# A change to a kernel

A Trainium2 kernel in raw Bass. Each change is traced through the code before it is run; then its result is given, and at the end why.

## The inputs

From the reference program:

~~~python
D_MODEL = 1024
BATCH = 1
SEQ = 512
DEPTH = 2
N_MIXERS = 2
N_A_LAYERS = (DEPTH + N_MIXERS - 1) // N_MIXERS
N_B_LAYERS = DEPTH // N_MIXERS
SSM_EXPAND = 2
D_INNER = SSM_EXPAND * D_MODEL
HEAD_DIM = 64
N_HEADS = D_INNER // HEAD_DIM
N_GROUPS = 4
HEADS_PER_GROUP = N_HEADS // N_GROUPS
D_STATE = 128
SSM_CONV = 4
CONV_DIM = D_INNER + 2 * N_GROUPS * D_STATE
D_IN_PROJ = 2 * D_INNER + 2 * N_GROUPS * D_STATE + N_HEADS
CHUNK = 128
DT_MIN = 0.001
DT_MAX = 0.1
CONV_KERNEL = 31
D_FF = -(-8 * D_MODEL // (3 * 256)) * 256
EPS = 1e-5
DEPTH_2 = 1
A_Q_HEADS = 8
A_KV_HEADS = 2
A_GROUP = A_Q_HEADS // A_KV_HEADS
WINDOW = 128
BLOCK = 128
B_HEADS = 4
B_VDIM = 2 * HEAD_DIM
A_WIDTH = A_Q_HEADS * HEAD_DIM
B_WIDTH = B_HEADS * B_VDIM
D_FF_2 = 256 * ((8 * D_MODEL // 3 + 255) // 256)
ROPE_THETA = 10000.0
EPS_2 = 1e-6
N_MOD = 9
NEG = -1e30
IN_COLS = sum(SPLIT_SIZES)
SPLIT_POINTS = tuple(int(v) for v in np.cumsum(SPLIT_SIZES)[:-1])
_drawn_inputs = setup_inputs
def setup_inputs(seed=0):
    out = dict(first_inputs(seed))
    for name, value in second_inputs(seed + 1).items():
        if name != "x":
            out[name + "_2"] = value
    return out
def setup_inputs(seed=0):
    import zlib
    import numpy as np
    out = dict(_drawn_inputs(seed))
    spreads = {}
    factors = {'cv_norm': 2.712,
     'cv_b_pw1': 6.397,
     'cv_dw_b': 3.545,
     'cv_ln_b': 6.996,
     'cv_b_pw2': 4.243,
     'b_mod_2': 3.29,
     'norm_ffn1_2': 8.0,
     'norm_mix_2': 8.0,
     'qn_a_2': 8.0,
     'kn_a_2': 22.417,
     'sink_a_2': 8.0,
     'qn_b_2': 8.0,
     'kn_b_2': 8.0,
     'lam_q1_2': 64.0,
     'lam_k1_2': 64.0,
     'lam_q2_2': 8.0,
     'lam_k2_2': 8.0,
     'subln_b_2': 64.0,
     'norm_ffn2_2': 24.181}
    for name, (base, spread) in spreads.items():
        noise = np.random.default_rng([zlib.crc32(name.encode()), seed]).standard_normal(out[name].shape)
        drawn = base * np.exp(spread * noise) if base else spread * noise
        out[name] = __import__('jax').numpy.asarray(drawn.astype(out[name].dtype))
    for name, factor in factors.items():
        out[name] = (out[name] * factor).astype(out[name].dtype)
    return out
~~~

## The kernel

This version passes the check below. Parts that the changes do not touch are left out, as marked.

~~~python
from contextlib import ExitStack
import numpy as np
import concourse.bass as bass
from concourse import mybir
F32 = mybir.dt.float32
F32R = mybir.dt.float32r
I32 = mybir.dt.int32
ACT = mybir.ActivationFunctionType
ALU = mybir.AluOpType
AX = mybir.AxisListType
MUL, ADD, SUB, MAX, MIN = ALU.mult, ALU.add, ALU.subtract, ALU.max, ALU.min
P = 128
T = 512
NT = 8
FF = 22
CT = 8
NRAW, NSPL = 2, 4
# ... lines 18 to 26 stand in the diff
       ("ffn_norm", 16), ("final_norm", 8), ("b_mod", 72), ("norm_ffn1", 8), ("norm_mix", 8),
       ("norm_ffn2", 8), ("qn_a", 1), ("kn_a", 1), ("qn_b", 1), ("kn_b", 1), ("subln", 1), ("sink", 8)]
VOFF = {}
NV = 0
# ... lines 31 to 33 left out
CST = [("ident", 128), ("mask01", 128), ("ones", 1), ("invf", 1), ("eps", 3)]
# ... lines 35 to 41 left out
NM = 0
# ... lines 43 to 45 left out
def constants():
# ... lines 47 to 52 left out
    cst[:, 257] = np.tile(inv.astype(np.float32), 4)
    cst[:, 258], cst[:, 259], cst[:, 260] = EPS, EPS2, EPS * EPS2
    mix = np.zeros((128, NM), np.float32)
    mix[:, 0:2] = (i[:, None] // 64) == np.arange(2)[None, :]
    rot = np.zeros((128, 128), np.float32)
# ... lines 58 to 61 left out
            rot[m - 32, m] = 1.0
    mix[:, 2:130] = rot
    band = np.zeros((128, 384), np.float32)
    band[:, 0:128] = np.where(i[None, :] >= i[:, None], 0.0, -1e30)
# ... lines 66 to 76 stand in the diff
    yield from (("b", 0, 0), ("c", 0, 0), ("dt", 0, 0), ("u", 0, 0), ("z", 0, 0), ("A", 0, 0), ("u", 0, 1), ("dec", 0, 0),
                ("u", 0, 2), ("z", 0, 1), ("B", 0, 0), ("u", 0, 3), ("z", 0, 2), ("C", 0, 0), ("z", 0, 3), ("D", 0, 0),
                ("b", 1, 0), ("E", 0, 0), ("c", 1, 0), ("E", 0, 1), ("u", 1, 0), ("E", 0, 2),
                ("u", 1, 1), ("E", 0, 3), ("F", 0, 0), ("u", 1, 2), ("A", 1, 0), ("H", 0, 0),
                ("u", 1, 3), ("I", 0, 0))
    for g in (1, 2):
        yield from (("z", g, 0), ("B", g, 0), ("z", g, 1), ("C", g, 0), ("z", g, 2), ("D", g, 0), ("z", g, 3),
# ... lines 84 to 146 left out
    def at(self, *key):
        if self.known is None:
            return None, 0
        name, n = self.known[key]
        return self.sems[name], n
# ... lines 152 to 169 left out
    def wait_ge(self, sem, value):
        if value > 0 and value > self.passed.get(id(sem), 0):
            self.passed[id(sem)] = value
            self.e.wait_ge(sem, value)
def build(nc, dram, steps):
    at, noted = steps.at, steps.noted
    stream = []
    with ExitStack() as ctx:
# ... lines 178 to 207 left out
        ident, mask01 = cst[:, 0:128], cst[:, 128:256]
        one = cst[:, 256:257]
# ... lines 210 to 215 left out
        def V(name, j=0):
            return vec[:, VOFF[name] + j:VOFF[name] + j + 1]
        def Vs(name, j, n):
            return vec[:, VOFF[name] + j:VOFF[name] + j + n]
# ... lines 220 to 222 left out
        def ps(*key):
            return banks[noted("bank", *key)][:, :]
        def cols(a, j):
# ... lines 226 to 229 left out
        def alloc(n):
            a = place[0]
            place[0] += n
            assert place[0] <= NA, (place[0], NA)
            return arena[:, a:a + n]
# ... lines 235 to 237 left out
        a0 = place[0]
# ... lines 239 to 246 left out
        de = [alloc(T) for _ in range(4)]
        acs = alloc(P)
        tokv = alloc(3 * P).rearrange("p (k c n) -> p k c n", k=3, c=4)
        eT = alloc(P).rearrange("p (c n) -> p c n", c=4)
        smallv = alloc(8)
        sel_f = alloc(32)
        place[0] = 0
        ff_t = [alloc(T) for _ in range(4)]
        mod_ring = [alloc(P * NT) for _ in range(3)]
        silu_t = alloc(P * NT)
        crow = arena[:, NA - P * NT:NA]
        place[0] = 0
# ... lines 259 to 270 stand in the diff
        qkb = [[alloc(T) for _ in range(3)] for _ in range(2)]
        sa = [alloc(T) for _ in range(NT)]
        aT = alloc(4 * T)
        tx = [alloc(T) for _ in range(3)]
        gb = tx[0:2] + qa + qkb[0][0:2]
        eB = [alloc(T) for _ in range(2)]
        eA = [alloc(3 * P), acc0, tmp[3]]
# ... lines 278 to 316 left out
        HV = {"mamba": 1, "f0": 5, "conv": 11, "f1": 12, "final": 18, "f2": 19, "mix": 25, "f3": 26}
# ... lines 318 to 321 left out
                "s4": (17, None, 0), "s5": (24, None, 0), "s6": (25, None, 0)}
        BEFORE = {"s0": None, "s1": ("sum", "z", 15), "s2": ("sum", "up", 0, FF - 1), "s3": ("sum", "pw", 0, 7)}
        ACC_BEFORE = {"s1": ("sum", "gq", 3), "s2": ("sum", "s1", "f"), "s3": ("sum", "s2", "f"), "s4": ("sum", "s3", "f"),
# ... lines 325 to 331 stand in the diff
            return 8 * (hd % 4) + 2 * qb + hd // 4
        def unit_of(u):
            return u // 8 + 4 * (u % 2), u // 2 % 4
# ... lines 335 to 360 left out
        def pe_program(e):
# ... lines 362 to 368 left out
            def bank(key, of):
                if of is ANY and steps.known:
                    turn.setdefault(of, -1)
                    b = turn[of] = min(ALL, key=let_go)
                else:
                    n = turn[of] = turn.get(of, -1) + 1
                    b = (of or ALL)[n % len(of or ALL)]
                if b in holds:
                    w.wait_ge(*at("free", *holds[b]))
                holds[b] = key
                steps.note(("bank", *key), b)
                return banks[b][:, :]
            def weights(tile):
                c, j = divmod(len(stream), CT)
                stream.append(tile)
                if c == 0 and j == 0:
                    w.wait_ge(*at("split", 0, "half"))
                if j == (4 if c == 0 else 0):
                    w.wait_ge(*at("split", c))
                s = c % NSPL
                return WH[:, s, j * P:(j + 1) * P], WL[:, s, j * P:(j + 1) * P], c, j == CT - 1
            def linear(keys, tiles, slots, ready, of, between=None):
                bs = [bank(k, o) for k, o in zip(keys, of if isinstance(of, list) else [of] * len(keys))]
                for i, x in enumerate(slots):
                    if between:
                        between(i)
                    for key, b, t in zip(keys, bs, tiles):
                        wh, wl, c, ends = weights(t[i])
                        w.wait_ge(*at(*ready(i)))
                        e.matmul(b, wh, XH[:, x, :], start=i == 0, stop=False)
                        e.matmul(b, wh, XL[:, x, :], start=False, stop=False)
                        p = e.matmul(b, wl, XH[:, x, :], start=False, stop=i == len(slots) - 1)
                        marks = [("used", c)] if ends else []
# ... lines 402 to 405 left out
                            p.then_inc(*did(*marks))
            X8 = list(range(8))
            ALL = tuple(range(8))
# ... lines 409 to 416 stand in the diff
                w.wait_ge(*at("acc", s, 6))
                token_sums(b, acc0, one, True, False)
                if second:
                    b2 = bank((s, "f2"), of)
                    w.wait_ge(*at("acc2", s, 6))
                    token_sums(b2, rs[1], one, True, False)
                w.wait_ge(*at("sq", s, 7))
                token_sums(b, tmp[3], one, False, True).then_inc(*did(("sum", s, "f")))
                if second:
                    w.wait_ge(*at("sq2", s, 7))
                    token_sums(b2, tmp[1], one, False, True).then_inc(*did(("sum", s, "f2")))
# ... lines 428 to 439 left out
            def mamba():
# ... lines 441 to 470 left out
                for what, g, i in mamba_order():
# ... lines 472 to 534 left out
                    elif what == "H":
                        b = bank(("gq", g), ANY)
                        w.wait_ge(*at("gacc", g, 3))
                        token_sums(b, acc0, one, True, True).then_inc(*did(("sum", "gq", g)))
# ... lines 539 to 544 left out
            def ffn(n):
                gate, up, down = ffn_tiles(n)
# ... lines 547 to 576 left out
                if n == 1:
                    bank(("acc", "s4"), (0,))
                    bank(("acc2", "s4"), (1,))
                    back(len(GROUPS) - 1, (2, 3, 4, 5, 6, 7))
                else:
                    back(len(GROUPS) - 1)
            def final_norm():
                sum_of("s4", ALL, True)
                w.wait_ge(*at("rstd", "s4b"))
                spread(("s4", "w2"), small("s4b"), ALL)
            def conformer():
                def x_at(i):
# ... lines 589 to 610 stand in the diff
                w.wait_ge(*at("rstd", "s2"))
                spread(("s2", "w"), small("s2"), CB)
                for i in range(2, NT):
                    linear([("pw", 0, 8 + i)], [pw1(8 + i)], X8, x_at, CB)
                    linear([("pw", 0, i)], [pw1(i)], X8, x_at, XB if i < IN_PSUM else CB)
                def squares_of(i):
                    w.wait_ge(*at("csq", i))
                    token_sums(var, tmp[i % 4], one, i == 0, i == NT - 1).then_inc(
                        *did(("vs", i), *((("sum", "var", 0),) if i == NT - 1 else ())))
                def mean_of(i):
                    w.wait_ge(*at("cen", i))
# ... lines 622 to 647 stand in the diff
                w.wait_ge(*at("var"))
                for n in range(2):
                    bank(("t", n), XB)
                spread(("vw", 0), small("var"), CB)
                def y_at(i):
                    return "x", "cv", i
                def pw2(m):
                    return column("cv_w_pw2", 0, m)
                linear([("p2", m) for m in range(4)], [pw2(m) for m in range(4)], list(range(8, 16)), y_at, CB)
                for m in range(4, NT):
                    linear([("p2", m)], [pw2(m)], list(range(8, 16)), y_at, CB)
            def mixer():
# ... lines 660 to 674 left out
                for what, n, i in mixer_order():
# ... lines 676 to 680 left out
                    elif what in ("k1", "q1"):
                        b = bank(("tf", n, i), ANY)
                        w.wait_ge(*at("sqr", n, i))
                        token_sums(b, tmp[SQ[n, i] % 2], blk, True, True).then_inc(*did(("sum", "tf", n, i)))
# ... lines 685 to 694 left out
                    elif what == "sA":
                        hd, qb = n, i
                        t, half = hd % 4, slice(64 * (hd // 4), 64 * (hd // 4) + 64)
                        k0, k1 = max(qb - 1, 0), min(qb + 1, 3)
# ... lines 699 to 707 left out
                    elif what == "pA":
                        hd, qb = n, i
                        k0, k1 = max(qb - 1, 0), min(qb + 1, 3)
# ... lines 711 to 721 left out
                    elif what == "sB":
                        hd, qb = n, i
                        q, k, _ = qkb[hd % 2]
                        w.wait_ge(*at("y", "q", hd))
                        w.wait_ge(*at("y", "k", hd))
                        for t in range(2):
                            half = slice(64 * t, 64 * t + 64)
# ... lines 729 to 741 left out
                    elif what == "nB":
                        b = bank(("of", n), ANY)
                        w.wait_ge(*at("osq", n))
                        token_sums(b, eB[1], one, True, True).then_inc(*did(("sum", "of", n)))
# ... lines 746 to 760 left out
        def act_program(e):
# ... lines 762 to 765 left out
            def round_weights(*key, ahead=AHEAD):
                while rounded[0] <= min(noted("chunk", *key) + ahead, CHUNKS - 1):
                    c = rounded[0]
                    rounded[0] += 1
                    if hi_on_act(c):
                        w.wait_ge(s_raw[c % NRAW], 16 * (c // NRAW + 1))
                        if c >= NSPL:
                            w.wait_ge(*at("used", c - NSPL))
                        A(WH[:, c % NSPL, :], raw[:, c % NRAW, :], ACT.Copy).then_inc(*did(("hi", c)))
            def sum_squares(s, m):
                v, gain, j = SUMS[s]
                w.wait_ge(*h_at(v, m))
                if gain:
                    if m == 0 and BEFORE[s]:
                        w.wait_ge(*at(*BEFORE[s]))
                    A(XH[:, m, :], h[:, m, :], ACT.Copy, scale=V(gain, j + m)).then_inc(*did(("xhi", s, m)))
# ... lines 782 to 799 left out
                A(out, ps(*of), ACT.Copy).then_inc(*did(key, ("free", *of)))
            def sqrt_table():
                A(junk, eps_col(EPS), ACT.Sqrt)
            def mamba():
# ... lines 804 to 833 left out
                def conv(m, n):
# ... lines 835 to 867 left out
                for steps.now, (what, g, i) in placed(0, mamba_order()):
# ... lines 869 to 889 left out
                    elif what == "dec":
                        w.wait_ge(*at("sum", "dec", 0))
                        A(tokv.rearrange("p k c n -> p (k c n)"), ps("dec", 0)[:, 0:3 * P], ACT.Copy).then_inc(
# ... lines 893 to 895 left out
                    elif what == "A":
# ... lines 897 to 899 left out
                        A(Btok, ps("Bt", g)[:, 0:3 * P], ACT.Copy).then_inc(*did(("Bt", g), ("free", "Bt", g)))
                    elif what == "D":
# ... lines 902 to 904 left out
                        A(Ist[:, 0, :], ps("S", g, 0), ACT.Copy).then_inc(*did(("I", g, 0), ("free", "S", g, 0)))
# ... lines 906 to 917 left out
                    elif what == "I":
                        if g >= 2:
                            w.wait_ge(*at("sum", "o", g - 2, 7))
                        for j in range(4):
                            w.wait_ge(*at("gn", g, j))
                            A(XH[:, 8 + 4 * par + j, :], zs[j], ACT.Copy).then_inc(*did(("xhi", "g", 4 * g + j)))
# ... lines 924 to 929 left out
            def ffn(n):
# ... lines 931 to 935 left out
                if n < 2:
# ... lines 937 to 942 left out
                    if n == 0:
                        w.wait_ge(s_c, 16)
                        A(silu_t, crow, ACT.Tanh, scale=0.5).then_inc(*did(("c_t",)))
# ... lines 946 to 948 left out
                def pair(g, i, j):
# ... lines 950 to 953 left out
                    A(t, ps("gate", n, j), ACT.Tanh, scale=0.5).then_inc(*did(("ft", n, j)))
                    w.wait_ge(*at("fa", n, j))
                    if g >= 2 and i == 0:
                        w.wait_ge(*at("sum", "down", n, g - 2, NT - 1))
                    A(XH[:, 8 + 4 * (g % 2) + i, :], ps("up", n, j), ACT.Copy).then_inc(*did(("xhi", "a", n, j)))
# ... lines 959 to 969 left out
                for g, js in enumerate(GROUPS):
                    late = []
# ... lines 972 to 988 left out
            def load_mod(k0, i):
# ... lines 990 to 992 left out
                if i < 3:
                    w.wait_ge(*at("h", 4 if k0 == 0 else 11, NT - 1))
                e.dma_start(mod_ring[n % 3], dram["w_mod"][n * P:(n + 1) * P, :]).then_inc(s_mod[n % 3], 16)
            def final_norm():
                w.wait_ge(*at("sum", "s4", "f"))
                v1, v = small("s4")[:, 0:4], small("s4b")[:, 0:4]
                A(v1, ps("s4", "f")[:, 0:4], ACT.Sqrt, bias=eps_col(EPS), scale=1.0 / (P * NT)).then_inc(*did(("sd", "s4")))
                w.wait_ge(*at("s4v"))
                A(v, v, ACT.Sqrt, bias=cst[:, COFF["eps"] + 2:COFF["eps"] + 3], scale=1.0 / (P * NT)).then_inc(*did(("sd", "s4b")))
                spread_rows(2, ("s4", "w2"))
                widen(rs[0], ("s4", "w"), ("r", "s4"))
            def spread_rows(n, of):
# ... lines 1005 to 1007 left out
                for j in range(NT):
                    w.wait_ge(*at("nrm", n, j))
                    A(XH[:, j, :], tmp[j % 2], ACT.Identity, bias=cols(bias, j)).then_inc(*did(("xhi", f"n{n}", j)))
            def tables(k):
                if k == 0:
                    w.wait_ge(*at("mod", 71))
                    e.dma_start(posi, dram["pos"].partition_broadcast(P)).then_inc(s_pos, 16)
                    e.dma_start(mixc, dram["mix"]).then_inc(s_mix, 16)
# ... lines 1016 to 1021 left out
                if k == 3:
                    w.wait_ge(*at("lam_s"))
                    A(lam[:, 0:2], lam[:, 0:2], ACT.Exp).then_inc(*did(("lam_e",)))
            def conformer():
# ... lines 1026 to 1051 stand in the diff
                        w.wait_ge(*at("vs", i - 4))
                    A(tmp[i % 4], cv[i], ACT.Square).then_inc(*did(("csq", i)))
                for i in range(NT):
                    round_weights("pw", 0, i)
                    g = cgl[i % 3]
                    w.wait_ge(*at("cg", i))
                    w.wait_ge(*at("hb"))
                    A(g, g, ACT.Tanh, bias=cols(hb, i), scale=0.5).then_inc(*did())
                    w.wait_ge(s_act, did.n)
                    A(g, g, ACT.Identity, bias=half_col, scale=0.5).then_inc(*did(("cgt", i)))
# ... lines 1062 to 1077 stand in the diff
                A(junk, eps_col(EPS), ACT.Tanh)
                round_weights("p2", 0, ahead=0)
                def gate(i):
                    w.wait_ge(*at("cn", i))
                    if i >= 2:
                        w.wait_ge(*at("cy", i - 2))
                    A(ps("t", i % 2), cv[i], ACT.Tanh, bias=cols(hlb, i), scale=cols(hg, i)).then_inc(*did(("cyt", i)))
                def linear_part(i):
                    A(tmp[i % 4], cv[i], ACT.Identity, bias=cols(hlb, i), scale=cols(hg, i)).then_inc(*did(("zi", i)))
                def high(i):
                    w.wait_ge(*at("cy", i))
                    w.wait_ge(*at("sum", "tap", 7))
                    A(XH[:, 8 + i, :], cv[i], ACT.Copy).then_inc(*did(("xhi", "cv", i)))
# ... lines 1091 to 1104 left out
            def mixer():
# ... lines 1106 to 1117 left out
                    out = A(X_AT[n, i], ps(n, i), ACT.Copy, **({} if scale is None else {"scale": scale}))
# ... lines 1119 to 1124 left out
                for steps.now, (what, n, i) in placed(5, mixer_order()):
                    if what == "l":
                        round_weights(n, i)
                        if n in ("ga", "gb"):
# ... lines 1129 to 1141 left out
                            A(dst, ps(n, i), ACT.Tanh, scale=0.5).then_inc(*did(("gt", n, i), ("free", n, i)))
# ... lines 1143 to 1149 left out
                    elif what == "v1":
# ... lines 1151 to 1153 left out
                        A(DST[n, i], ps("vt", n, i), ACT.Copy).then_inc(*did(("y", n, i), ("free", "vt", n, i)))
                    elif what == "sA":
# ... lines 1156 to 1161 left out
                        A(v[:, 3:4], V("sink", hd), ACT.Exp, bias=v[:, 1:2]).then_inc(*did(("xA", hd, qb)))
                    elif what == "vA":
# ... lines 1164 to 1169 left out
                        A(rs[u % 2][:, 0:m], ps("vA", hd, qb)[:, 0:m], ACT.Copy).then_inc(*did(("pT", hd, qb), ("free", "vA", hd, qb)))
                    elif what == "oA":
                        w.wait_ge(*at("pA", n + 4, 3))
                        w.wait_ge(*at("sum", "down", 2, len(GROUPS) - 1, NT - 1))
                        A(XH[:, 8 + n, :], ps("OA", n), ACT.Copy).then_inc(*did(("xhi", "oa", n)))
# ... lines 1175 to 1185 left out
                    elif what == "tB":
# ... lines 1187 to 1190 left out
                        A(aT.rearrange("p (k q) -> p k q", k=4)[:, :, qb * P:(qb + 1) * P], blocks4(ps("tB", hd, qb)),
                          ACT.Copy).then_inc(*did(("aT", hd, qb), ("free", "tB", hd, qb)))
# ... lines 1193 to 1201 left out
                    elif what == "mB":
                        w.wait_ge(*at("on", n))
                        A(XH[:, 12 + n, :], tmp[2], ACT.Copy).then_inc(*did(("xhi", "ob", n)))
                for m in range(NT):
# ... lines 1206 to 1209 left out
                    A(XH[:, m, :], sa[m], ACT.Copy).then_inc(*did(("xhi", "m", m)))
# ... lines 1211 to 1222 left out
        def dve_program(e):
            w = Waits(e)
            did = steps.counter("dve")
            TT, TS = e.tensor_tensor, e.tensor_scalar
            def STT(out, a, s, b, op0, op1):
                return e.scalar_tensor_tensor(out=out, in0=a, scalar=s, in1=b, op0=op0, op1=op1)
# ... lines 1229 to 1233 left out
            def sum_squares(s, m):
# ... lines 1235 to 1239 left out
                if 1 <= m < NT - 1:
                    last = m == NT - 2
# ... lines 1242 to 1270 left out
            def mamba():
# ... lines 1272 to 1332 left out
                def conv(m, n):
# ... lines 1334 to 1396 left out
                for steps.now, (what, g, i) in placed(0, mamba_order()):
# ... lines 1398 to 1413 left out
                    elif what == "dec":
                        w.wait_ge(*at("acd", 0))
                        for c in range(4):
                            rows, cc = slice(32 * c, 32 * c + 32), slice(c * P, (c + 1) * P)
# ... lines 1418 to 1472 left out
            def spread_rows(n, of, gain, v):
# ... lines 1474 to 1477 left out
                for j in range(NT + 1):
# ... lines 1479 to 1484 left out
                    if j:
                        i = j - 1
                        w.wait_ge(*at("xhi", f"n{n}", i))
                        STT(XL[:, i, :], tmp[i % 2], cols(bias, i), XH[:, i, :].bitcast(F32), ADD, SUB).then_inc(
                            *did(("x", f"n{n}", i)))
            def modulate(i):
# ... lines 1491 to 1494 left out
                if i % NT == NT - 1:
                    own()
                    v = modv[:, i - NT + 1:i + 1]
                    TT(v, v, Vs("b_mod", i - NT + 1, NT), ADD).then_inc(*did(("mods", i // NT)))
            def ffn(n):
                if n == 0:
                    w.wait_ge(*at("c_t"))
                    STT(crow, silu_t, 1.0, crow, ADD, MUL).then_inc(*did())
                    own()
                    TS(crow, crow, 0.5, None, MUL).then_inc(*did())
# ... lines 1505 to 1516 left out
                def pair(g, i, j):
# ... lines 1518 to 1522 left out
                    STT(t, t, 1.0, y, ADD, MUL).then_inc(*did(("free", "gate", n, j)))
                    w.wait_ge(*at("sum", "up", n, j))
                    if n < 2:
                        STT(u, u, 0.5, r, MUL, MUL).then_inc(*did())
# ... lines 1527 to 1529 left out
                    else:
                        STT(u, t, 0.5, u, MUL, MUL).then_inc(*did(("fa", n, j)))
# ... lines 1532 to 1542 left out
                scale = None if n < 2 else gains[(None, None, 0, 2)[n]][1]
# ... lines 1544 to 1548 left out
                for g, js in enumerate(GROUPS):
                    late = []
# ... lines 1551 to 1561 left out
            def gains_of():
                for i in range(9):
                    w.wait_ge(*at("mods", i))
                for n, (name, sc, g, half) in enumerate((("norm_ffn1", 1, 2, 0.5), ("norm_mix", 4, 5, 1.0), ("norm_ffn2", 7, 8, 0.5))):
                    a, b = gains[n]
                    STT(a, modv[:, 8 * sc:8 * sc + 8], 1.0, Vs(name, 0, 8), ADD, MUL)
                    TS(b, modv[:, 8 * g:8 * g + 8], half, None, MUL).then_inc(*did(("gains", n)))
                w.wait_ge(*at("gains", 2))
                TT(gain_f, gains[0][0], Vs("final_norm", 0, 8), MUL).then_inc(*did(("gain_f",)))
            def final_norm():
                v1, v2 = small("s4")[:, 0:4], small("s4b")[:, 0:4]
                w.wait_ge(*at("sd", "s4"))
                TS(v2, ps("s4", "f")[:, 0:4], EPS2, None, MUL).then_inc(*did(("free", "s4", "f")))
                e.reciprocal(v1, v1).then_inc(*did(("rstd", "s4")))
                own()
                w.wait_ge(*at("sum", "s4", "f2"))
                TT(v2, v2, ps("s4", "f2")[:, 0:4], ADD).then_inc(*did(("s4v",), ("free", "s4", "f2")))
# ... lines 1579 to 1581 left out
            def stream_normed():
                w.wait_ge(*at("r", "s4"))
                for j in range(NT):
                    STT(h[:, j, :], h[:, j, :], V("final_norm", j), rs[0], MUL, MUL).then_inc(*did(("h", 18, j)))
            def tables(k):
                if k == 1:
# ... lines 1588 to 1590 left out
                    TS(t_pos, t_pos, cst[:, COFF["invf"]:COFF["invf"] + 1], None, MUL).then_inc(*did())
                if k in (1, 2):
# ... lines 1593 to 1597 left out
                    TS(t_n, t_pos, 1.0 / (2 * np.pi), 0.25 * (1 - i), MUL, ADD).then_inc(*did())
                    own()
                    TS(t_n, t_n, big, big, ADD, SUB).then_inc(*did())
                    own()
                    STT(r, t_n, -c1, t_pos, MUL, ADD).then_inc(*did())
                    own()
                    STT(r, t_n, -c2, r, MUL, ADD).then_inc(*did())
                    own()
                    STT(r, t_n, -c3, r, MUL, ADD).then_inc(*did())
                    own()
                    if i == 0:
                        TS(r, r, np.pi / 2, None, ADD).then_inc(*did())
                        own()
                    TS(r, r, 3.1415925, -3.1415925, MIN, MAX).then_inc(*did(("ang", i)))
                if k == 3:
# ... lines 1613 to 1620 left out
                    w.wait_ge(*at("lam_e"))
                    TT(lam[:, 2:3], lam[:, 0:1], lam[:, 1:2], SUB).then_inc(*did())
                    own()
# ... lines 1624 to 1648 stand in the diff
                        d.then_inc(*did(*((("cv", i), ("free", "pw", 0, i)) if k == K - 2 and i < IN_PSUM else ())))
                        n = did.n
# ... lines 1651 to 1658 stand in the diff
                    for i in range(0, NT, 2):
                        pair = [chain(i), chain(i + 1)]
                        while pair:
                            for c in list(pair):
                                try:
                                    next(c)
                                except StopIteration:
                                    pair.remove(c)
                                else:
                                    yield
                conv = convolved()
                def until(i):
                    while any(j not in ready for j in range(i + 1)):
                        next(conv, None)
                def more(n):
                    for _ in range(n):
                        next(conv, None)
                for i in range(NT):
# ... lines 1677 to 1685 left out
                    if TAPS[i]:
                        STT(xp[i][:, K - 1:K - 1 + T], y, V("b_pw1", i), g, ADD, MUL).then_inc(
                            *did(("glu", i), ("free", "pw", 0, i)))
                    else:
                        STT(y, y, V("b_pw1", i), g, ADD, MUL).then_inc(*did(("glu", i)))
                    more((0, 7, 9, 1, 1, 1, 1, 1)[i])
                    if TAPS[i]:
                        a0 = by_pe.index(i) * W
                        n = K - 1 + T
                        w.wait_ge(*at("xp_hi", i))
                        TT(fl[:, a0:a0 + n], xp[i][:, 0:n], fh[:, a0:a0 + n].bitcast(F32), SUB).then_inc(*did(("xp_lo", i)))
                        more(8)
                HALF, N = NT // 2, P * NT
                def centre(i):
# ... lines 1700 to 1706 stand in the diff
                until(5)
# ... lines 1708 to 1718 stand in the diff
                own()
                STT(v, m, -float(N), m, MUL, MUL).then_inc(*did())
                own()
# ... lines 1722 to 1725 left out
                def less_mean(i):
                    w.wait_ge(*at("sum", "mw", 1))
                    w.wait_ge(*at("csq", i))
                    TT(cv[i], cv[i], ps("mw", 1), SUB).then_inc(*did(("cl", i), *((("free", "mw", 1),) if i == NT - 1 else ())))
                def scaled(i):
                    w.wait_ge(*at("sum", "vw", 0))
                    w.wait_ge(*at("cl", i))
                    TT(cv[i], cv[i], ps("vw", 0), MUL).then_inc(*did(("cn", i), *((("free", "vw", 0),) if i == NT - 1 else ())))
                def gated(i):
                    w.wait_ge(*at("cyt", i))
                    w.wait_ge(*at("zi", i))
                    STT(cv[i], ps("t", i % 2), 1.0, tmp[i % 4], ADD, MUL).then_inc(
# ... lines 1738 to 1741 left out
                TS(tmp[0], cv[0], cols(hg, 0), cols(hlb, 0), MUL, ADD).then_inc(*did(("zi", 0)))
# ... lines 1743 to 1757 left out
            def mixer():
# ... lines 1759 to 1764 left out
                TS(gs, V("subln"), 1.0 - (0.8 - 0.6), None, MUL).then_inc(*did(("gq",)))
                own()
                def unturned(n, i):
# ... lines 1768 to 1770 left out
                    STT(DST[n, i], ps(n, i), gain_of(n), cos, MUL, MUL).then_inc(*did(("free", n, i)))
# ... lines 1772 to 1782 left out
                late = []
                def finish(keep=0):
                    while len(late) > keep:
                        what, hd, qb = late.pop(0)
                        if what == "sA":
# ... lines 1788 to 1793 left out
                            TS(ex, ex, v[:, 5:6], None, MUL).then_inc(*did(("pr", hd, qb)))
                        else:
# ... lines 1796 to 1800 left out
                            TS(eB[0], eB[0], v[:, 4:5], None, MUL).then_inc(*did())
                            own()
                            STT(eB[0], eB[1], v[:, 1:2], eB[0], MUL, ADD).then_inc(*did(("eB", hd, qb)))
                for steps.now, (what, n, i) in placed(5, mixer_order()):
                    if what not in ("sA", "sB", "tB", "vA", "pA"):
                        finish()
                    if what == "l" and n in ("ga", "gb"):
                        dst = sa[i] if n == "ga" else gb[i]
                        w.wait_ge(*at("gt", n, i))
                        TS(dst, dst, 0.5, 0.5, MUL, ADD).then_inc(*did(("g", n, i)))
# ... lines 1811 to 1820 left out
                    elif what == "sA":
                        hd, qb = n, i
                        u = unit(hd, qb)
                        k0, k1 = max(qb - 1, 0), min(qb + 1, 3)
# ... lines 1825 to 1834 left out
                        TS(v[:, 1:2], v[:, 0:1], f, V("sink", hd), MUL, MAX).then_inc(*did())
                        own()
                        TS(v[:, 1:2], v[:, 1:2], -1.0, None, MUL).then_inc(*did(("mA", hd, qb)))
# ... lines 1838 to 1855 left out
                    elif what == "mB":
                        w.wait_ge(*at("sum", "ow", n))
                        STT(tmp[2], tmp[2], gs, ps("ow", n), MUL, MUL).then_inc(*did(("on", n), ("free", "ow", n)))
# ... lines 1859 to 1874 left out
        def pool_program(e):
            w = Waits(e)
            did = steps.counter("pool")
            for c in range(HEAD, CHUNKS):
# ... lines 1879 to 1882 left out
                else:
                    w.wait_ge(s_raw[r], 16 * (c // NRAW + 1))
                    if c >= NSPL:
                        w.wait_ge(*at("used", c - NSPL))
                    e.tensor_copy(hi, x).then_inc(*did(("hi", c)))
                    w.wait_ge(s_pool, did.n)
                e.tensor_tensor(lo, x, hi.bitcast(F32), SUB).then_inc(*did(("split", c)))
# ... lines 1890 to 1892 left out
        def _(e):
            pe_program(e)
        @block.scalar
        def _(e):
            act_program(e)
        @block.vector
        def _(e):
            dve_program(e)
        @block.gpsimd
        def _(e):
            pool_program(e)
        @block.sync
        def _(e):
            sp_program(e)
    return stream
# ... lines 1908 to 1915 stand in the diff
            for c0, cn in cols:
                w[c, r:r + rn, q:q + cn] = g[name][i, r0:r0 + rn, c0:c0 + cn]
                q += cn
            r += rn
    vec = np.zeros((P, NV), np.float32)
    def put(name, a):
        a = np.asarray(a).reshape(-1, a.shape[-1])
        o = VOFF[name]
        vec[0:a.shape[1], o:o + a.shape[0]] = a.T
    def feats(name, a):
        put(name, np.asarray(a).reshape(-1, P))
# ... lines 1927 to 1951 left out
    cst, mix, band = constants()
# ... lines 1953 to 1977 left out
~~~

## The check

Each version is built for the chip and then run in the instruction-level simulator with its race detector on. The run must end, and the outputs must be finite and agree with the reference within bounds. A version can fail by a data race, a semaphore race, a deadlock, NaN or inf, wrong values, a read of memory that it has not written, or a refusal by the build. The simulator fills memory that was never written with NaN and refuses most reads of bytes that still belong to an earlier tile.

## Change 1, to the kernel above

~~~diff
--- before.py
+++ after.py
@@ -18,9 +18,9 @@
 AHEAD = 3
 NX = 16
 K = 31
-TAPS = [0, 0, 0, 14, 18, 22, 22, 16]
+TAPS = [0, 0, 0, 24, 30, 30, 30, 30]
 EPS, EPS2 = 1e-5, 1e-6
-TILES = (41 * 8 + 16 * 8) + 4 * (44 * 8 + 22 * 8) + (16 * 8 + 8 * 8) + (34 * 8 + 2 * 8 * 4 + 8 * 8)
+TILES = (41 * 8 + 16 * 8) + 4 * (44 * 8 + 22 * 8) + (16 * 8 + sum(TAPS) // 2 + 8 * 8) + (34 * 8 + 2 * 8 * 4 + 8 * 8)
 CHUNKS = -(-TILES // CT)
 VEC = [("ssm_norm", 8), ("conv_w", 96), ("conv_b", 24), ("dt_bias", 1), ("a_log", 1), ("d", 16), ("gate_norm", 16),
        ("cv_norm", 8), ("b_pw1", 16), ("dw_w", 248), ("dw_b", 8), ("ln_g", 8), ("ln_b", 8), ("b_pw2", 8),
@@ -66,11 +66,13 @@
     band[:, 256:384] = np.where(i[None, :] <= i[:, None], 0.0, -1e30)
     return cst, mix, band
 GROUPS = [[0, 1]] + [list(range(a, a + 4)) for a in range(2, FF, 4)]
-CHUNK0 = {"mamba": 0, "f0": 57, "conv": 123, "f1": 147, "f2": 213, "mix": 279, "f3": 329}
+CHUNK0 = {"mamba": 0, "f0": 57, "conv": 123, "taps": 139, "p2": 148, "f1": 156, "f2": 222, "mix": 288, "f3": 338}
 HEAD = 4
 def hi_on_act(c):
     if c < CHUNK0["f0"]:
         return c >= 25 and c % 2 == 1
+    if CHUNK0["taps"] <= c < CHUNK0["p2"]:
+        return False
     return not any(CHUNK0[f] <= c < CHUNK0[f] + 12 for f in ("f0", "f1", "f2", "f3"))
 FIRST = (16, 20, 0, 1, 2, 3)
 def mamba_order():
@@ -259,12 +261,10 @@
         W = K - 1 + T + 2
         xp = [alloc(W) for _ in range(NT)]
         cv = [alloc(T) for _ in range(NT)]
-        wlo = alloc(8 * K)
         cgl = [alloc(T) for _ in range(3)]
         fh, fl = (X[:, 8:16, :].rearrange("p s n -> p (s n)") for X in (XH, XL))
         by_pe = [i for i in range(NT) if TAPS[i]]
         IN_PSUM = 3
-        diags = [(fh[:, a:a + P], fl[:, a:a + P]) for a in range(len(by_pe) * W, NT * T - P + 1, P)]
         place[0] = 0
         qa = [alloc(T) for _ in range(4)]
         ka, va = alloc(T), alloc(T)
@@ -325,7 +325,6 @@
                       "s5": ("sum", "s4", "f"), "s6": ("sum", "vA", 7, 3)}
         NEXT = ["s2", "s4", "s5", None]
         conv_list = [conv_tile(x) for x in mamba_order() if x[0] in ("u", "b", "c")]
-        tap_list = [(i, k) for i in range(NT) for k in range(TAPS[i])]
         SQ_LIST = [x[1:] for x in mixer_order() if x[0] in ("k0", "q0")]
         SQ = {x: k for k, x in enumerate(SQ_LIST)}
         def unit(hd, qb):
@@ -409,8 +408,9 @@
             def token_sums(b, src, mat, start, stop):
                 n = mat.shape[1]
                 for c in range(4):
-                    p = e.matmul(b[:, c * n:(c + 1) * n], src[:, c * P:(c + 1) * P], mat, start=start and c == 0,
-                                 stop=stop and c == 3)
+                    for q in range(0, P, 32):
+                        p = e.matmul(b[q:q + 32, c * n:(c + 1) * n], src[:, c * P + q:c * P + q + 32], mat,
+                                     start=start and c == 0, stop=stop and c == 3)
                 return p
             def sum_of(s, of, second=False):
                 b = bank((s, "f"), of)
@@ -589,22 +589,22 @@
                     return "x", "s2", i
                 def pw1(c):
                     return column("cv_w_pw1", 0, c)
-                def taps(i, k0=0, k1=K):
+                halves = (slice(0, 64), slice(64, 128))
+                def taps(i, k0, k1):
                     if k0 == 0:
-                        tap_bank[i] = bank(("tap", i), CB)
-                    b = tap_bank[i]
+                        tap_banks[i] = bank(("tap", i, 0), (0, 2, 4)), bank(("tap", i, 1), (1, 3))
                     a0 = by_pe.index(i) * W
                     w.wait_ge(*at("xp_lo", i))
-                    for k in range(k0, min(k1, TAPS[i])):
-                        n = sum(TAPS[:i]) + k
-                        gh, gl = diags[n % len(diags)]
-                        w.wait_ge(*at("diag", i, k))
-                        e.matmul(b, gh, fh[:, a0 + k:a0 + k + T], start=k == 0, stop=False)
-                        e.matmul(b, gh, fl[:, a0 + k:a0 + k + T], start=False, stop=False)
-                        p = e.matmul(b, gl, fh[:, a0 + k:a0 + k + T], start=False, stop=k == TAPS[i] - 1)
-                        p.then_inc(*did(("tap", i, k), *((("sum", "tap", i),) if k == TAPS[i] - 1 else ())))
+                    for k in range(k0, k1, 2):
+                        wh, wl, c, ends = weights(("taps", 0, i, k))
+                        last = k == TAPS[i] - 2
+                        for n, (d, x) in enumerate(((wh, fh), (wh, fl), (wl, fh))):
+                            for r, b in zip(halves, tap_banks[i]):
+                                p = e.matmul(b, d[r, :], x[r, a0 + k + 1:a0 + k + 1 + T], start=k + n == 0, stop=last and n == 2)
+                        if ends or last:
+                            p.then_inc(*did(*([("used", c)] if ends else []), *([("sum", "tap", i)] if last else [])))
                 CB, XB = (0, 1, 2, 3, 4), (5, 6, 7)
-                tap_bank = {}
+                tap_banks = {}
                 linear([("pw", 0, 8), ("pw", 0, 0), ("pw", 0, 9), ("pw", 0, 1)], [pw1(8), pw1(0), pw1(9), pw1(1)], X8, x_at,
                        [CB, XB, CB, XB])
                 sum_of("s2", CB)
@@ -622,26 +622,34 @@
                     p = token_sums(mean, cv[i], one, i == 4, i == NT - 1)
                     if i == NT - 1:
                         p.then_inc(*did(("sum", "mean", 1)))
-                taps(3)
-                taps(4)
+                taps(3, 0, 24)
+                taps(4, 0, 30)
+                taps(5, 0, 8)
                 b = bank(("mean", 0), XB)
-                for i, (t, k0, k1) in enumerate(((5, 0, 8), (5, 8, 16), (5, 16, K), (6, 0, 6))):
-                    taps(t, k0, k1)
+                def mean_of_first(i):
                     w.wait_ge(*at("cv", i))
-                    p = token_sums(b, cv[i], one, i == 0, i == 3)
-                p.then_inc(*did(("sum", "mean", 0)))
-                taps(6, 6, 14)
+                    return token_sums(b, cv[i], one, i == 0, i == 3)
+                taps(5, 8, 18)
+                mean_of_first(0)
+                taps(5, 18, 30)
+                mean_of_first(1)
+                taps(6, 0, 8)
+                taps(6, 8, 18)
+                mean_of_first(2)
+                taps(6, 18, 24)
+                mean_of_first(3).then_inc(*did(("sum", "mean", 0)))
+                taps(6, 24, 30)
                 w.wait_ge(*at("mean", 0))
                 spread(("mw", 0), small("mean", 0), XB)
-                taps(6, 14)
+                taps(7, 0, 6)
                 mean, var = bank(("mean", 1), XB), bank(("var", 0), XB)
                 for i in range(4):
-                    taps(7, 2 * i, 2 * i + 2)
+                    taps(7, 6 + 4 * i, 10 + 4 * i)
                     squares_of(i)
                 for i in range(4, NT):
-                    taps(7, 4 * i - 8, 4 * i - 6)
+                    if i < 6:
+                        taps(7, 4 * i + 6, 4 * i + 10)
                     mean_of(i)
-                    taps(7, 4 * i - 6, 4 * i - 4)
                     squares_of(i)
                 w.wait_ge(*at("mean", 1))
                 spread(("mw", 1), small("mean", 1), XB)
@@ -1026,26 +1034,11 @@
                 for key in (("pw", 0, 8), ("pw", 0, 0), ("pw", 0, 9), ("pw", 0, 1)):
                     round_weights(*key)
                 root(("s2",), small("s2")[:, 0:4], ("s2", "f"), EPS, 1.0 / (P * NT))
-                w_all = Vs("dw_w", 0, 8 * K)
-                w.wait_ge(*at("sum", "down", 0, len(GROUPS) - 1, NT - 1))
-                A(fh[:, 0:8 * K], w_all, ACT.Copy).then_inc(*did(("whi",)))
                 widen(rs[0], ("s2", "w"), ("r", "s2"))
-                def diagonals():
-                    for i, k in tap_list:
-                        n = sum(TAPS[:i]) + k
-                        gh, gl = diags[n % len(diags)]
-                        if n >= len(diags):
-                            w.wait_ge(*at("tap", *tap_list[n - len(diags)]))
-                        w.wait_ge(*at("wlo"))
-                        A(gh, ident, ACT.Copy, scale=V("dw_w", 8 * k + i))
-                        A(gl, ident, ACT.Copy, scale=wlo[:, 8 * k + i:8 * k + i + 1]).then_inc(*did(("diag", i, k)))
-                        yield
-                diagonal = diagonals()
-                def diagonals_to(n):
-                    while built[0] < min(n, len(tap_list)):
-                        next(diagonal)
-                        built[0] += 1
-                built = [0]
+                def late_taps(i):
+                    w.wait_ge(*at("sum", "tap", i))
+                    A(cv[i][0:64, 1:T], ps("tap", i, 0)[64:128, 0:T - 1], ACT.Copy)
+                    A(cv[i][64:128, 1:T], ps("tap", i, 1)[0:64, 0:T - 1], ACT.Copy).then_inc(*did(("late", i)))
                 def square(i):
                     w.wait_ge(*at("cen", i))
                     if i >= 4:
@@ -1062,16 +1055,15 @@
                     if TAPS[i]:
                         a0 = by_pe.index(i) * W
                         w.wait_ge(*at("glu", i))
-                        w.wait_ge(*at("wlo"))
+                        w.wait_ge(*at("sum", "down", 0, len(GROUPS) - 1, NT - 1))
                         A(fh[:, a0:a0 + K - 1 + T], xp[i][:, 0:K - 1 + T], ACT.Copy).then_inc(*did(("xp_hi", i)))
+                for i in by_pe[:-1]:
+                    late_taps(i)
+                sqrt_table()
+                for i in range(NT):
+                    square(i)
                     if i == 5:
-                        diagonals_to(len(diags))
-                first = sum(TAPS[:7])
-                for i in range(NT):
-                    diagonals_to(first + (2 * i if i < 4 else 4 * i - 8) + len(diags) - 1)
-                    if i == 0:
-                        sqrt_table()
-                    square(i)
+                        late_taps(7)
                 w.wait_ge(*at("varv"))
                 v = small("var")[:, 0:4]
                 A(v, v, ACT.Sqrt, bias=eps_col(EPS), scale=1.0 / (P * NT)).then_inc(*did(("sd", "var")))
@@ -1624,25 +1616,29 @@
                     TS(lam[:, 3:4], lam[:, 2:3], 0.8 - 0.6, -1.0, ADD, MUL).then_inc(*did(("lam",)))
             def conformer():
                 invert(("s2",), small("s2")[:, 0:4])
-                w.wait_ge(*at("whi"))
-                w_all = Vs("dw_w", 0, 8 * K)
-                TT(wlo, w_all, fh[:, 0:8 * K].bitcast(F32), SUB).then_inc(*did(("wlo",)))
                 TS(hb, Vs("b_pw1", 8, 8), 0.5, None, MUL)
                 TS(hg, Vs("ln_g", 0, 8), 0.5, None, MUL)
                 TS(hlb, Vs("ln_b", 0, 8), 0.5, None, MUL)
                 e.memset(half_col, 0.5).then_inc(*did(("hb",)))
                 for i in by_pe:
                     e.memset(xp[i][:, 0:K - 1], 0.0).then_inc(*did())
+                    e.memset(cv[i][:, 0:1], 0.0).then_inc(*did())
                 own()
                 r = rs[0]
                 w.wait_ge(*at("r", "s2"))
                 def chain(i):
                     x = ps("pw", 0, i) if i < IN_PSUM else xp[i][:, K - 1:K - 1 + T]
                     w.wait_ge(*at("glu", i))
-                    TS(cv[i], x, V("dw_w", 8 * (K - 1) + i), V("dw_b", i), MUL, ADD).then_inc(*did())
-                    n = did.n
-                    yield
-                    for k in range(TAPS[i], K - 1):
+                    n = 0
+                    if TAPS[i]:
+                        for _ in range(12 if i == 3 else 0):
+                            yield
+                        w.wait_ge(*at("late", i))
+                    else:
+                        TS(cv[i], x, V("dw_w", 8 * (K - 1) + i), V("dw_b", i), MUL, ADD).then_inc(*did())
+                        n = did.n
+                        yield
+                    for k in range(TAPS[i], K if TAPS[i] else K - 1):
                         w.wait_ge(s_dve, n)
                         late = K - 1 - k
                         d = STT(cv[i][:, late:T], x[:, 0:T - late], V("dw_w", 8 * k + i), cv[i][:, late:T], MUL, ADD)
@@ -1651,8 +1647,10 @@
                         yield
                     if TAPS[i]:
                         w.wait_ge(s_dve, n)
-                        w.wait_ge(*at("sum", "tap", i))
-                        TT(cv[i], cv[i], ps("tap", i), ADD).then_inc(*did(("cv", i), ("free", "tap", i)))
+                        for half in range(2):
+                            r = slice(64 * half, 64 * half + 64)
+                            STT(cv[i][r, :], ps("tap", i, half)[r, :], V("dw_b", i)[r, :], cv[i][r, :], ADD, ADD).then_inc(
+                                *did(("free", "tap", i, half), *((("cv", i),) if half else ())))
                     ready.add(i)
                 ready = set()
                 def convolved():
@@ -1700,7 +1698,6 @@
                     w.wait_ge(*at("cv", i))
                     TT(cv[i], cv[i], ps("mw", 0), SUB).then_inc(*did(("cen", i), *((("free", "mw", 0),) if i == NT - 1 else ())))
                 until(3)
-                more(14)
                 w.wait_ge(*at("sum", "mean", 0))
                 v = small("mean", 0)[:, 0:4]
                 TS(v, ps("mean", 0)[:, 0:4], 1.0 / (P * HALF), None, MUL).then_inc(*did(("mean", 0), ("free", "mean", 0)))
@@ -1708,11 +1705,9 @@
                 w.wait_ge(*at("sum", "mw", 0))
                 for i in range(HALF + 2):
                     centre(i)
-                    more(2)
                 for i in range(HALF + 2, NT):
                     until(i)
                     centre(i)
-                    more(2)
                 w.wait_ge(*at("sum", "mean", 1))
                 m, v = small("mean", 1)[:, 0:4], small("var")[:, 0:4]
                 TS(m, ps("mean", 1)[:, 0:4], 1.0 / N, None, MUL).then_inc(*did(("mean", 1), ("free", "mean", 1)))
@@ -1908,8 +1903,13 @@
 def layout(inputs, stream):
     g = {k: np.asarray(v) for k, v in inputs.items()}
     w = np.zeros((CHUNKS, P, CT * P), np.float32)
+    lanes = np.arange(P)
     for t, (name, i, rows, cols) in enumerate(stream):
         c, j = divmod(t, CT)
+        if name == "taps":
+            for s in range(2):
+                w[c, lanes, j * P + (lanes + 64 * s) % P] = g["cv_dw_w"][i, cols + 1 - s, rows * P:(rows + 1) * P]
+            continue
         r = 0
         for r0, rn in rows:
             q = j * P
~~~

### Trace

1. Hunks in order.
 - TAPS becomes 24,30,30,30,30 for tiles 3..7. TILES gains `sum(TAPS)//2`, and CHUNK0 gains "taps" and "p2".
 - `hi_on_act` gives the tap chunks to Pool.
 - Arena: `wlo` and `diags` go, so `cgl` moves down by 248. `tap_list` goes.
 - `token_sums` splits each matmul into four 32-column pieces.
 - PE `taps` works on 64-row halves, two taps per weight tile, with PSUM banks from (0,2,4) and (1,3).
 - PE order of taps and means is rewritten.
 - ACT loses the diagonals and gains `late_taps` into `cv`.
 - DVE: `wlo` goes, a `cv` column memset is added, `chain` is rewritten, and `more(14)` and two `more(2)` go.
 - `layout` fills the tap tiles.

2. Chunk counts. sum(TAPS) = 24+4*30 = 144, so there are 72 tap tiles, or 9 chunks. conv starts at 123 with 128 pw tiles = 16 chunks, giving 139 for taps. 139+9 = 148 for p2, +8 = 156 for f1, +66 = 222, +66 = 288, +50 = 338. All match the new table. PE takes all pw tiles, then taps, then p2, so chunk boundaries fall on kinds.

3. Tap arithmetic. `layout` puts dw[k+1] on column l and dw[k] on column (l+64)%128 of lane l. The rhs is x[a0+k+1+t]. In the bank of half 0, rows 0..63 hold tap k+1 at time t, and rows 64..127 hold tap k of channels 0..63 as needed at time t+1. `A(cv[i][0:64, 1:T], ps("tap", i, 0)[64:128, 0:T - 1], ACT.Copy)` shifts exactly that, and half 1 mirrors it. Is column 0 of `cv` lost? Even taps k<=28 at t=0 read xp[k], inside the 30 zeros, so the memset 0 is right. The last read ends at a0+28+1+512 = a0+541, within the 542 columns written.

4. Row halves and PSUM. The Trainium skill's PSUM page says different row tiles must not access one bank at once. Half 0 goes to a bank of (0,2,4) and half 1 to a bank of (1,3), which share none. Each half's first matmul has `start=k + n == 0`, and each bank has only one group.

5. `token_sums`. The output b[q:q+32] starts at 0/32/64/96 with M=32. The start flag falls at c==0 for each q. The same PSUM page gives the zero region as bank times quadrant, so each quadrant is cleared once and the others keep their bits. Matmuls complete in program order, so the increment on the last one covers the sixteen. That closes.

6. Removed waits. "whi" and "wlo" guarded the copy of `dw_w` in `fh`; ACT's own wait for the last `down` sum, which stood before that copy, protected `fh` against the FFN's last reads. `w.wait_ge(*at("sum", "down", 0, len(GROUPS) - 1, NT - 1))` now stands before each write of `fh`, and DVE's `fl` write follows `xp_hi`. Memset of `cv[i][:, 0:1]`: cv[3] begins at 4352+1536 = 5888, inside `silu_t` (5120..6144). The printed use there is DVE's own STT in `ffn(0)`, and the memset is followed by `own()`. The remaining uses of `silu_t` are in lines left out.

7. DVE chain progress, by hand. In the glu loop the printed `more` calls give 0+7+9+1+1+1+1+1 = 21, plus 8 for each of five tap tiles = 61. Chains 0 and 1 each yield 1+30 = 31 times, so the pair yields 62 and printed calls leave it one short. Does a chain block on a later glu? Not on the printed calls, since they stay inside pair (0,1).

8. `until(3)` runs pair (2,3). Chain 2 yields 31 times. Chain 3 yields 12 times empty, waits `late` 3, then does k=24..30 for 7 yields, and ends on its 20th call, issuing the frees of tap 3. Chain 2 ends on its 32nd call. No yield follows that end, so the generator enters pair (4,5): chain 4 waits `late` 4, issues STT k=30 and yields. Now 0..3 are ready and `until(3)` returns. Chain 4 has not issued its final two STTs, so `("free", "tap", 4, half)` has not been signalled.

9. The next DVE instruction. With `more(14)` removed, it is `w.wait_ge(*at("sum", "mean", 0))`. `until(5)`, which would finish chain 4, comes after the TS that reads that mean.

10. PE banks. `n = turn[of] = turn.get(of, -1) + 1` rotates for each tuple.
 - (0,2,4): tap 3→0, 4→2, 5→4, 6→0, 7→2.
 - (1,3): tap 3→1, 4→3, 5→1, 6→3, 7→1.

 Tap 5 half 1 waits on the free of tap 3, which chain 3 gives in `until(3)`: no cycle, as tap 3's sum precedes it. Tap 6 half 1 takes bank 3, whose holder is ("tap",4,1); between them only `bank(("mean", 0), XB)` is asked for, in banks 5..7. So `w.wait_ge(*at("free", *holds[b]))` waits for chain 4's final STT of half 1.

11. Where does PE do that? The order is taps(5,8,18), mean_of_first(0), taps(5,18,30), mean_of_first(1), `taps(6, 0, 8)` with k0 == 0 taking the banks, taps(6,8,18), mean_of_first(2), taps(6,18,24), then `mean_of_first(3).then_inc(*did(("sum", "mean", 0)))`. The signal DVE waits for thus lies behind the bank DVE must free. Could an earlier PE wait make the bank wait vanish? `passed` skips only values already reached, and the free's count lies beyond DVE's blocked wait, so no. The old code gave taps five distinct banks of CB, so no such edge existed.

12. Could ACT break the cycle? `late_taps(5)` may pass, but `late_taps(6)` needs tap 6's sum. ACT never issues the DVE free. Lines 1677 to 1685 are left out, but another route would need chain 4 to finish within the glu loop, at least 62+31+19+2 yields against 61 printed.

13. Other places. The final STTs take one PSUM input with `cv` and `dw_b` starting on the same partitions. `late` orders ACT's bank reads before them. Tap 7 takes bank 2 (tap 4) and bank 1 (tap 5); that point lies beyond the stall.

14. Forecast: the arithmetic, chunks and operand rules hold on the printed lines. PE should stop at bank 3 for tap 6, waiting for tap 4's release, while DVE stops at the first mean, which PE issues later. This cycle is fixed by program order on both engines, so it occurs on every schedule, and the run should end in a deadlock.

Verdict before the run: it deadlocks (chance of passing: 4 in 100).

### Result

The version deadlocked.

~~~text
DeadlockException: Deadlock detected!
simulate(): machine quiescent with 68 timeline(s) still parked — deadlock:
  core 0 I-13954: parked on SemWait { wait: SyncWait { sync_type: semaphore, id: 100, ant_name: Some("s_pe"), wait_mode: sem_ge_imm, wait_value: Some(312), wait_reg: None }, receive_overhead_ns: 8 }
  core 0 I-17148: parked on SemWait { wait: SyncWait { sync_type: semaphore, id: 100, ant_name: Some("s_pe"), wait_mode: sem_ge_imm, wait_value: Some(310), wait_reg: None }, receive_overhead_ns: 7 }
[cut]
~~~

## Trying a fix

Steps 8 to 11 found it. By their order, `s_pe` 310 is likely DVE's wait for `("sum", "mean", 0)` and 312 ACT's for tap 6: chunk 145's `used` comes between. The message is cut before PE's bank wait. Chain 4 must finish first.

~~~diff
--- before.py
+++ after.py
@@ -1698,5 +1698,5 @@
                     w.wait_ge(*at("cv", i))
                     TT(cv[i], cv[i], ps("mw", 0), SUB).then_inc(*did(("cen", i), *((("free", "mw", 0),) if i == NT - 1 else ())))
-                until(3)
+                until(4)
                 w.wait_ge(*at("sum", "mean", 0))
                 v = small("mean", 0)[:, 0:4]
~~~

`until(4)` issues tap 4's frees before the first mean. The same call finishes chain 5 and enters chain 6, which waits for `late` 6; PE reaches tap 6's sum without `("mean", 0)`, so that wait closes no cycle. Tap 7 then finds banks 2 and 1 released, and of the centres chain 7's `late` needs only 0 to 5, already issued. The new risk is a fault after the stall, in left-out lines or in values. Chance of passing: 85 in 100.

The patched version passed the check.

The pass confirms that finishing chain 4 before the first mean removes the deadlock; the patched version was not run on a chip. It cures the fault and keeps every line of the change: `until(3)`, the one line it alters, already stood in the kernel before the change. What it gives up: DVE's first mean now also comes after `late` 6, and so after tap 6's sum, an order that the release of bank 3 does not itself need. The printed bank turns show no other place to mend.

## Why change 1 failed

The deciding rule is program order in the code: a wait cannot be met by a signal that is issued only after that wait has passed. Here PE's wait for bank 3 and DVE's wait for the first mean each hold back the signal that the other needs. The Trainium skill's page on debugging hangs names unsatisfiable semaphore waits as a hang cause, so a chip would hang too (not run).

Before the change the same `until(3)` was harmless, because the five taps took five different `CB` banks.

The trace in hindsight. Steps 8 to 11 decided it. Recounting confirms 61 printed calls, 62 yields for the first pair, 19 for chain 3, and the bank turns.

Step 6 is false in "The printed use there is DVE's own STT in `ffn(0)`": ACT's `A(silu_t, crow, ACT.Tanh, scale=0.5)` is also printed and writes those bytes. The STT waits for its `c_t`.

Step 10 is too strong in saying that between tap 4 and tap 6 only `bank(("mean", 0), XB)` is asked for: tap 5's banks 4 and 1 and tap 6's own bank 0 are asked for there too. None is bank 3, so its holder is still tap 4.

Steps 6 and 12 touch left-out lines. The deadlock, and the pass of the patched version, which differs only in `until(4)`, settle both doubts.

To carry over. For each reuse of a bank or a buffer that waits for its old holder, find the instruction that releases that holder, and check that nothing its engine must wait for first, directly or through other engines, is issued behind that reuse. A move to smaller bank rotations makes new reuses to check. With generator-driven chains, count where the generator is suspended, since the call that readies one tile can leave the next half issued.
